# A change to a kernel

A Trainium2 kernel in raw Bass. Each change is traced through the code before it is run; then its result is given, and at the end why.

## The inputs

From the reference program:

~~~python
D_MODEL = 1024
BATCH = 1
SEQ = 512
DEPTH = 2
GRID_W = 64
CTX_LEN = 256
N_EVEN = (DEPTH + 1) // 2
N_ODD = DEPTH // 2
RNN_WIDTH = D_MODEL // 2
LRU_HEADS = 8
LRU_HEAD_DIM = RNN_WIDTH // LRU_HEADS
LRU_CONV = 4
LRU_C = 8.0
LRU_A_MIN = 0.9
LRU_A_MAX = 0.999
HYENA_WIDTH = D_MODEL // 2
HYENA_ORDER = 2
HYENA_SHORT_CONV = 3
FILTER_EMB = 33
FILTER_HIDDEN = 64
HYENA_DECAY_TARGET = 1e-2
HYENA_FAST_PCT = 0.3
HYENA_SLOW_PCT = 1.5
HYENA_SHIFT = 0.05
IN_WIDTH = 2 * RNN_WIDTH + (HYENA_ORDER + 1) * HYENA_WIDTH
CONF_KERNEL = 31
N_EXPERTS = 16
EC_CAPACITY = 2
EXPERT_FF = 1024
N_MOD = 6
EPS = 1e-6
DEPTH_2 = 1
N_MIXERS = 4
MIX_WIDTH = 256
HEAD_DIM = 64
N_HEADS = 4
NORM_EPS = 1e-6
NEG_INF = -1e30
GDN_CONV = 4
GDN_CHUNK = 64
SG_CHUNK = 128
SG_GROUPS = 4
SG_GROUP_DIM = MIX_WIDTH // SG_GROUPS
RWKV_DECAY_RANK = 64
RWKV_A_RANK = 64
RWKV_GN_EPS = 64e-5
RW_WIDTH = 3 * MIX_WIDTH + RWKV_DECAY_RANK + RWKV_A_RANK
NSA_KV_DIM = HEAD_DIM
NSA_CMP_LEN = 32
NSA_SEL_BLOCK = 64
def setup_inputs(seed=0):
    out = dict(first_inputs(seed))
    for name, value in second_inputs(seed + 1).items():
        if name != "x":
            out[name + "_2"] = value
    return out
def setup_inputs(seed=0):
    import zlib
    import numpy as np
    out = dict(_drawn_inputs(seed))
    spreads = {}
    factors = {'conv_a_b': 2.772,
     'lru_br': 51.932,
     'lru_bi': 27.395,
     'conv_b_b': 6.671,
     'filt_freq': 2.904,
     'cf_b1': 8.0,
     'cf_dw_b': 7.293,
     'cf_ln_b': 8.0,
     'cf_b2': 8.0,
     'sg_ln_gain_2': 4.685,
     'sg_ln_bias_2': 32.819,
     'sg_b_s_2': 3.004,
     'rw_w_up_2': 3.293,
     'rw_a0_2': 5.545,
     'rw_k_k_2': 136.26,
     'rw_k_a_2': 3.283,
     'rw_gn_bias_2': 8.0,
     'nsa_cmp_pos_2': 4.99,
     'gdn_norm_2': 2.736,
     'rw_gn_gain_2': 2.978}
    for name, (base, spread) in spreads.items():
        noise = np.random.default_rng([zlib.crc32(name.encode()), seed]).standard_normal(out[name].shape)
        drawn = base * np.exp(spread * noise) if base else spread * noise
        out[name] = jnp.asarray(drawn.astype(out[name].dtype))
    for name, factor in factors.items():
        out[name] = (out[name] * factor).astype(out[name].dtype)
    return out
~~~

## The kernel

This version passes the check below. Parts that the changes do not touch are left out, as marked.

~~~python
import itertools
import math
import numpy as np
import concourse.bass as bass
from concourse import mybir
F32 = mybir.dt.float32
ALU = mybir.AluOpType
ACT = mybir.ActivationFunctionType
AXX = mybir.AxisListType.X
P = 128
T = 512
D = 1024
KD = D // P
# ... lines 14 to 26 left out
GRID_W = 64
CF_K = 31
# ... lines 29 to 63 left out
def shape_constants():
# ... lines 65 to 90 left out
    cd, cm = np.zeros((P, 4, 32)), np.zeros((P, 4, 32))
# ... lines 92 to 107 left out
    rows = [p % 32 == 8 * i + 4 * (np.arange(P)[None, :] // 64) for i in range(4)]
    return np.concatenate(sums + rows + [p // 32 == np.arange(4)[None, :]], 1).astype(np.float32)
def dft_constants():
    half = T // 2
# ... lines 112 to 135 left out
class Kernel:
# ... lines 137 to 139 left out
        sb = lambda name, shape: nc.alloc_sbuf_tensor(name, shape, F32)
# ... lines 141 to 143 left out
        self.H = sb("normed", [P, KD, T])
# ... lines 145 to 156 left out
        self.bank = [nc.alloc_psum_tensor(f"bank{i}", [P, 512], F32) for i in range(8)]
        self.base = -(-nc.sbuf_base // 32) * 32
# ... lines 159 to 163 left out
    def up(self, sem, name=None, step=1):
        s = self.sem(sem)
        self.count[sem] += step
        if name is not None:
            assert name not in self.counted, name
            self.counted[name] = (sem, self.count[sem])
        return s, step
    def at(self, name):
        sem, value = self.known[name] if self.known else ("vector", 1)
        return self.sem(sem), value
    def vec(self, ins, name=None):
        ins.then_inc(*self.up("vector", name))
        self.nc.vector.wait_ge(self.sems["vector"], self.count["vector"])
    def act(self, ins, name=None):
        ins.then_inc(*self.up("scalar", name))
        self.nc.scalar.wait_ge(self.sems["scalar"], self.count["scalar"])
    def mm(self, out, lhsT, rhs, start=True, stop=True):
        return self.nc.tensor.matmul(out, lhsT, rhs, start=start, stop=stop, skip_group_check=True)
# ... lines 182 to 186 left out
    def here_as(self, name, sem):
        self.counted[name] = (sem, self.count[sem])
    def vector_of(self, name, i=0, n=1, parts=P):
        o = VOFF[name] + i
        return self.V[0:parts, o:o + n]
# ... lines 192 to 194 left out
    def blocks(self, name, i):
        return self.a[name][i].rearrange("p (k c) -> p k c", c=P)
class Place:
    def __init__(self, nc, at):
        self.nc, self.next = nc, at
    def sb(self, name, shape):
        t = self.nc.alloc_sbuf_tensor_at(name, shape, F32, offset=self.next)
        self.next += -(-4 * math.prod(shape[1:]) // 32) * 32
        assert self.next <= self.nc.sbuf_usable_end, name
        return t
    def then(self):
        return Place(self.nc, self.next)
# ... lines 207 to 229 left out
def strips_tensor(k, name, c, kd, src, b):
    t = k.nc.tensor
    t.wait_ge(*k.at(f"{name}.sq{c}"))
    for g in range(4):
        ins = k.mm(k.bank[b][32 * g:32 * g + 32, 0:P], k.con("ones", 0, 32), src[:, g * P:(g + 1) * P], c == 0, c == kd - 1)
    ins.then_inc(*k.up("tensor", f"{name}.sum{c}"))
def square_scalar(k, name, c, dst, src, ready, scale=1.0):
    k.nc.scalar.wait_ge(*k.at(ready))
    k.act(k.nc.scalar.activation(dst, src, ACT.Square, scale=scale), f"{name}.sq{c}")
# ... lines 239 to 248 left out
    rows = k.RT[:, i, :] if rows is None else rows
# ... lines 250 to 263 left out
        k.vec(v.scalar_tensor_tensor(out=dst(c), in0=src(c), scalar=k.GA[:, slot, c:c + 1], in1=k.bank[b][:, :],
                                     op0=ALU.mult, op1=ALU.mult), f"{name}.scaled{c}")
def rms_tensor(k, name, kd, n, b=7):
    for c in range(kd):
        k.nc.tensor.wait_ge(*k.at(f"{name}.sq{c}"))
# ... lines 269 to 272 left out
    for _ in stream:
# ... lines 274 to 277 left out
        k.act(k.nc.scalar.activation(dst(c), dst(c), ACT.Identity, bias=shift(c)), f"{name}.shifted{c}")
# ... lines 279 to 284 left out
def project_steps(k, name, sources, free=(None, None)):
    p = k.nc.sync
    for i, src in enumerate(sources):
        last = f"{name}.mm{i - 2}" if i >= 2 else free[i]
        if last:
            p.wait_ge(*k.at(last))
        p.dma_start(k.W[:, i % 2, :, :], src).then_inc(*k.up(f"w{i % 2}", f"{name}.w{i}", 16))
        yield
def project_tensor(k, name, n_chunks, rhs, n, behind=None, ready=None):
    t = k.nc.tensor
    for i in range(n_chunks):
        t.wait_ge(*k.at(f"{name}.w{i}"))
        if i >= 2:
            t.wait_ge(*k.at(f"{name}.out{i - 2}"))
        for c in range(KD):
            if i == 0 and ready:
                t.wait_ge(*k.at(f"{ready}{c}"))
            ins = k.mm(k.bank[i % 2][:, 0:n], k.W[:, i % 2, c, :], rhs(c), c == 0, c == KD - 1)
        ins.then_inc(*k.up("tensor", f"{name}.mm{i}"))
        if behind:
            behind(i)
# ... lines 306 to 309 left out
LOW, UPPER = slice(0, T // 2), slice(T // 2, T)
class Pairs:
    def __init__(self, k, at, name, banks):
        self.w1 = at.sb(name + "_w", [P, 2, KD, P])
        self.s = at.sb(name + "_s", [P, 2, 4, 4, P])
        self.t = at.sb(name + "_t", [P, 4, 4, T // 2])
        self.u = at.sb(name + "_u", [P, 3, T // 2])
        self.w = (k.W, self.w1)
        self.banks = banks
def pairs_sync(k, f, name, sources, free):
    for i in range(len(sources) // 2):
        k.nc.sync.wait_ge(*k.at(f"{name}.d{i - 2}" if i >= 2 else free[i]))
        for e in range(2):
            k.nc.sync.dma_start(f.w[i % 2][:, e, :, :], sources[2 * i + e]).then_inc(*k.up(f"{name}{i % 2}{e}", f"{name}.w{i}.{e}", 16))
        yield
def pairs_tensor(k, f, name, x, n_pairs, behind, ready=None):
    t = k.nc.tensor
    def product(dst, w, y, start=True):
        for c in range(4):
            ins = k.mm(dst, w[:, c, :], y[:, c, :], start and c == 0, c == 3)
        return ins
    for i in range(n_pairs):
        a, b = (k.bank[n] for n in f.banks[i % 2])
        w0, w1 = f.w[i % 2][:, 0, :, :], f.w[i % 2][:, 1, :, :]
        s1, s2, s3, s4 = (f.s[:, i % 2, n, :, :] for n in range(4))
        t1, t2, t3, t4 = (f.t[:, n, :, :] for n in range(4))
# ... lines 336 to 346 left out
        else:
# ... lines 348 to 351 left out
            product(a[:, UPPER], s2, t2, False).then_inc(*k.up("tensor", f"{name}.a{i}"))
            product(b[:, LOW], s1, t1)
            product(b[:, UPPER], s3, t3, False).then_inc(*k.up("tensor", f"{name}.b{i}"))
            t.wait_ge(*k.at(f"{name}.u{i}"))
            product(a[:, LOW], w0[:, 4:8, :], x[:, 4:8, LOW], False).then_inc(*k.up("tensor", f"{name}.c{i}"))
            t.wait_ge(*k.at(f"{name}.c22.{i}"))
            product(b[:, LOW], s4, x[:, 4:8, UPPER], False)
            product(b[:, UPPER], w1[:, 4:8, :], t4, False).then_inc(*k.up("tensor", f"{name}.d{i}"))
# ... lines 360 to 363 left out
def pair_weights_vector(k, f, name, i):
    v = k.nc.vector
    w0, w1, s = f.w[i % 2][:, 0, :, :], f.w[i % 2][:, 1, :, :], f.s[:, i % 2, :, :, :]
    for e in range(2):
        v.wait_ge(*k.at(f"{name}.w{i}.{e}"))
    k.vec(v.tensor_tensor(s[:, 0, :, :], w1[:, 0:4, :], w1[:, 4:8, :], ALU.add))
    k.vec(v.tensor_tensor(s[:, 1, :, :], s[:, 0, :, :], w0[:, 0:4, :], ALU.subtract))
    k.vec(v.tensor_tensor(s[:, 2, :, :], w0[:, 0:4, :], w1[:, 0:4, :], ALU.subtract))
    k.vec(v.tensor_tensor(s[:, 3, :, :], w0[:, 4:8, :], s[:, 1, :, :], ALU.subtract), f"{name}.s{i}")
def pair_inputs_vector(k, f, x):
    v, t = k.nc.vector, f.t
    k.vec(v.tensor_tensor(t[:, 0, :, :], x[:, 0:4, UPPER], x[:, 0:4, LOW], ALU.subtract))
    k.vec(v.tensor_tensor(t[:, 1, :, :], x[:, 4:8, UPPER], t[:, 0, :, :], ALU.subtract))
    k.vec(v.tensor_tensor(t[:, 2, :, :], x[:, 4:8, UPPER], x[:, 0:4, UPPER], ALU.subtract))
    k.vec(v.tensor_tensor(t[:, 3, :, :], x[:, 4:8, LOW], t[:, 1, :, :], ALU.subtract))
# ... lines 379 to 382 left out
    def add(x, y, e, done=None):
# ... lines 384 to 409 left out
def dwconv_vector(k, dst, src, n, wname, w0, stride, ntap, lead, bname=None, b0=0, name=None):
    v, last = k.nc.vector, [j for j in range(ntap) if j != lead][-1]
    bias = None if bname is None else k.vector_of(bname, b0)
# ... lines 413 to 416 left out
    for j in range(ntap):
        d = j - lead
        if d:
            lo, hi = max(0, -d), min(n, n - d)
# ... lines 421 to 436 left out
        k.vec(v.scalar_tensor_tensor(out=tmp3, in0=tmp3, scalar=1.0 / d, in1=tmp2, op0=ALU.add, op1=ALU.mult))
    k.vec(v.scalar_tensor_tensor(out=tmp, in0=tmp3, scalar=1.0, in1=tmp, op0=ALU.add, op1=ALU.mult))
    k.vec(v.tensor_scalar(x, x, 0.0, None, ALU.max))
    k.vec(v.scalar_tensor_tensor(out=x, in0=tmp, scalar=2.0, in1=x, op0=ALU.mult, op1=ALU.add), f"{name}.softplus")
# ... lines 441 to 445 left out
ROWS = [(layer, n) for layer in range(2) for n in range(24)]
NEARLY = 4 * KD
def adaln_sync(k, wm, lo, hi, free=()):
    p, slots = k.nc.sync, wm.shape[1]
    for n in range(lo, hi):
        layer, j = ROWS[n]
        if n - slots >= lo:
            p.wait_ge(*k.at(f"ad.row{n - slots}"))
        elif n - lo < len(free):
            p.wait_ge(*k.at(free[n - lo]))
        src = k.a["w_mod"][layer].rearrange("(k p) c -> k p c", p=P)[j % KD][:, (j // KD) * 2048:(j // KD + 1) * 2048]
        p.dma_start(wm[:, (n - lo) % slots, :], src).then_inc(*k.up(f"wm{lo}_{(n - lo) % slots}", f"ad.w{n}", 16))
        yield
def adaln_tensor(k, wm, cs, lo, hi, rows):
    t, slots = k.nc.tensor, wm.shape[1]
    for n in range(lo, hi):
        g, c = n // KD, n % KD
        t.wait_ge(*k.at(f"ad.w{n}"))
        if c == 0 and g >= 2:
            t.wait_ge(*k.at(f"ad.mods{g - 2}"))
# ... lines 466 to 468 left out
        ins.then_inc(*k.up("tensor", f"ad.row{n}"))
# ... lines 470 to 474 left out
def turned_tensor(k, g, rows):
    k.nc.tensor.wait_ge(*k.at("consts"))
    k.nc.tensor.wait_ge(*k.at(f"ad.rows{g}"))
    for j in range(4):
        ins = k.turn(k.bank[4 + g % 2][:, j * P:(j + 1) * P], rows[:, j * P:(j + 1) * P])
    ins.then_inc(*k.up("tensor", f"ad.turned{g}"))
# ... lines 481 to 491 left out
def rows_vector(k, g, rows):
    k.nc.vector.wait_ge(*k.at(f"ad.row{KD * g + KD - 1}"))
    k.vec(k.nc.vector.tensor_copy(rows[:, :], k.bank[4 + g % 2][:, :]), f"ad.rows{g}")
def mods_vector(k, g):
    v, layer, i = k.nc.vector, g // 3, g % 3
    v.wait_ge(*k.at(f"ad.turned{g}"))
    turned = k.bank[4 + g % 2][:, :].rearrange("p (j q r) -> p q j r", q=4, r=32)
    bias = k.vector_of("b_mod", 48 * layer + 16 * i, 16).rearrange("p (q j) -> p q j", q=4)
# ... lines 500 to 503 left out
    for _ in range(n):
# ... lines 505 to 507 left out
        self.wm = at.sb("wmod", [P, 3, 2048])
        self.w3 = at.sb("filt_w3", [P, 4, RW])
        self.both = at.sb("filt_both", [P, RW])
# ... lines 511 to 521 left out
        at = Place(k.nc, k.base)
# ... lines 523 to 543 left out
        self.wm = k.X[:, :, :].rearrange("p (s c) t -> p s (c t)", s=2)
def filter_loads(k, m):
    s, a, f = k.nc.scalar, k.a, m.filters
    s.dma_start(f.w12[0:FEMB, 0, :], a["filt_w1"]).then_inc(*k.up("filt_w1", "sp.w1", 16))
# ... lines 548 to 569 left out
    for _ in range(count):
# ... lines 571 to 592 left out
    for c, _ in enumerate(rms_tensor(k, "rx", KD, T, 6)):
# ... lines 594 to 596 left out
    for j, _ in enumerate(bins_tensor(k, f, 0)):
# ... lines 598 to 601 left out
    for _ in taps_tensor(k, f, 1):
# ... lines 603 to 605 left out
    t, bank = k.nc.tensor, k.bank
# ... lines 607 to 623 left out
    t, bank = k.nc.tensor, k.bank
# ... lines 625 to 641 left out
def sine_vector(k, ps, layer, dst, name):
# ... lines 643 to 647 left out
    c1 = 6.28125
    k.vec(v.scalar_tensor_tensor(out=dst, in0=q, scalar=-c1, in1=dst, op0=ALU.mult, op1=ALU.add))
    k.vec(v.scalar_tensor_tensor(out=dst, in0=q, scalar=-(2 * math.pi - c1), in1=dst, op0=ALU.mult, op1=ALU.add))
    k.vec(v.tensor_scalar(dst, dst, 3.1415925, -3.1415925, ALU.min, ALU.max), name)
def opening_vector(k, m, f):
    v, bank, SPL = k.nc.vector, k.bank, k.SPL
# ... lines 654 to 702 left out
    v, bank, q, parts = k.nc.vector, k.bank, f.q, f.parts
# ... lines 704 to 721 left out
    k.vec(k.nc.vector.scalar_tensor_tensor(out=dst, in0=src, scalar=k.GA[:, slot, c:c + 1], in1=r, op0=ALU.mult, op1=ALU.mult),
          f"{name}.scaled{c}")
# ... lines 724 to 774 left out
def block_sync(k, n):
    if n >= 2:
        k.nc.sync.wait_ge(*k.at(f"in{n - 2}.mm"))
    k.nc.sync.dma_start(k.W[:, n % 2, :, :], k.blocks("w_in", BLOCKS[n])).then_inc(*k.up(f"w{n % 2}", f"in{n}.w", 16))
# ... lines 779 to 784 left out
        ins = k.mm(k.bank[b][:, :], k.W[:, n % 2, c, :], k.H[:, c, :], c == 0, c == KD - 1)
# ... lines 786 to 792 left out
        ins = k.mm(k.bank[6][:, 0:TC], k.W[:, n % 2, c, :], m.xc[:, c, :], c == 0, c == KD - 1)
# ... lines 794 to 799 left out
def unit_tensor(k, m, u):
    t, bank = k.nc.tensor, k.bank
    c, n, x, _, _ = unit_of(m, u)
# ... lines 803 to 809 left out
    s, bank = k.nc.scalar, k.bank
# ... lines 811 to 829 left out
    k.vec(v.scalar_tensor_tensor(out=s, in0=a, scalar=1.0, in1=s, op0=ALU.add, op1=ALU.mult))
    k.vec(v.scalar_tensor_tensor(out=h, in0=a, scalar=1.0, in1=h, op0=ALU.add, op1=ALU.mult))
# ... lines 832 to 849 left out
    t, bank = k.nc.tensor, k.bank
# ... lines 851 to 863 left out
def hyena_bins_tensor(k, m, o):
    t, bank = k.nc.tensor, k.bank
    t.wait_ge(*k.at("hy.dft"))
    t.wait_ge(*k.at(f"hy{o}.time3"))
    for j in range(NT):
        if j >= 2:
            t.wait_ge(*k.at(f"hy{o}.product{j - 2}"))
# ... lines 871 to 876 left out
    v, bank, kf, sd = k.nc.vector, k.bank, m.kf, m.sd
# ... lines 878 to 889 left out
def hyena_back_tensor(k, m, o):
    t, bank = k.nc.tensor, k.bank
    t.wait_ge(*k.at("hy.idft"))
    t.wait_ge(*k.at(f"hy{o}.product{NT - 1}"))
# ... lines 894 to 899 left out
def hyena_out_vector(k, m, o, c):
    v, z, b = k.nc.vector, m.pr[:, 8 + c, :], k.bank[c]
    front, back = z[:, 0:T // 2], z[:, T - 1:T // 2 - 1:-1]
    bias = k.vector_of("filt_bias", 4 * o + c)
    v.wait_ge(*k.at(f"hy{o}.back{c}"))
    k.vec(v.scalar_tensor_tensor(out=front, in0=front, scalar=bias, in1=b[:, 0:TC], op0=ALU.mult, op1=ALU.add))
    k.vec(v.scalar_tensor_tensor(out=back, in0=back, scalar=bias, in1=b[:, 0:TC], op0=ALU.mult, op1=ALU.add))
# ... lines 907 to 911 left out
def out_sync(k, m, experts):
    p = k.nc.sync
    for i in range(KD):
        if i == 3:
# ... lines 916 to 918 left out
            p.wait_ge(*k.at(f"hy1.product{NT - 1}"))
# ... lines 920 to 922 left out
        p.dma_start(out_weights(k, m, i % 3), k.blocks("w_out", i)).then_inc(*k.up(f"wo{i % 3}", f"wo.w{i}", 16))
def out_half_tensor(k, m, i, q):
    for c in range(4 * q, 4 * q + 4):
        ins = k.mm(k.bank[4 + i % 4][:, :], out_weights(k, m, i % 3)[:, c, :], m.pr[:, 4 + c, :], c == 0, c == KD - 1)
# ... lines 927 to 950 left out
        k.vec(v.scalar_tensor_tensor(out=k.X[:, i, :], in0=k.bank[4 + i % 4][:, :], scalar=k.MOD[:, 0, 16 + i, 0:1],
                                     in1=k.X[:, i, :], op0=ALU.mult, op1=ALU.add), f"wo.out{i}")
ROWS_BEHIND = (5, 7, 9, 11, 13, 14, 15)
ROWS_WITH = {7: 1, 9: 1, 11: 1, 13: 1, 15: 1, 16: 1, 17: 2, 18: 1}
def mixer0_sync(k, m, experts):
    p, a = k.nc.sync, k.a
    all_steps(adaln_sync(k, m.filters.wm, 0, KD))
    rows = adaln_sync(k, m.filters.wm, KD, 2 * KD, [f"ad.row{n}" for n in (6, 7, 5)])
    for _ in range(3):
        next(rows)
    p.wait_ge(*k.at("lru.clear"))
    p.dma_start(m.gw[0:64, :, 0:64], a["lru_w"][0]).then_inc(*k.up("lru_w0", "lru.w0", 16))
    p.dma_start(m.gw[64:128, :, 64:128], a["lru_w"][1]).then_inc(*k.up("lru_w1", "lru.w1", 16))
# ... lines 964 to 966 left out
    p.wait_ge(*k.at(f"ad.row{2 * KD - 1}"))
    p.dma_start(m.fw[:, :, :], a["dft"].rearrange("p (k t) -> p k t", k=2)).then_inc(*k.up("dft", "hy.dft", 16))
    p.dma_start(m.inv[:, :, :], a["idft"].rearrange("p (k t) -> p k t", k=8)).then_inc(*k.up("idft", "hy.idft", 16))
    rows = adaln_sync(k, m.wm, 2 * KD, NEARLY)
# ... lines 971 to 976 left out
        for _ in range(ROWS_WITH.get(n, 0)):
            next(rows)
    all_steps(rows)
    p.wait_ge(*k.at(f"ad.row{NEARLY - 1}"))
    p.dma_start(k.X[:, :, :], a["x_fm"].rearrange("p (k t) -> p k t", k=KD)).then_inc(*k.up("x_in", "x.again", 16))
    out_sync(k, m, experts)
def mixer0_tensor(k, m, experts):
# ... lines 984 to 987 left out
    t.wait_ge(*k.at(f"mx.shifted{KD - 1}"))
    t.wait_ge(*k.at("lru.w0"))
    t.wait_ge(*k.at("lru.w1"))
    rows = adaln_tensor(k, m.wm, k.cs, 2 * KD, NEARLY, k.mrow)
# ... lines 992 to 1024 left out
    rows = adaln_vector(k, 2 * KD, NEARLY)
# ... lines 1026 to 1088 left out
        L, at = f"_{layer}", Place(k.nc, k.base)
        self.layer, self.name = layer, f"e{layer}"
        ring = at.sb("experts" + L, [P, NRING - 2, 4, FF])
# ... lines 1092 to 1094 left out
        self.sl = at.sb("slots" + L, [P, NT, NE])
# ... lines 1096 to 1101 left out
        self.gate = at.sb("gate" + L, [P, 2, 2])
# ... lines 1103 to 1119 left out
        up = [(i, q, e, j) for i in range(NPAIR) for e in range(2) for j in range(2) for q in (1, 3)]
# ... lines 1121 to 1130 left out
def unit_sync(k, m, n, h=None):
    i, q, e, j = m.order[n]
    dst = m.ring[n % NRING]
    if q == 2:
        src = k.a["exp_w2"][m.layer].rearrange("i f j p (k c) -> i f j p k c", k=4)[i, e, j]
    else:
        src = k.a[f"exp_w{q}"][m.layer].rearrange("e j p (k f) -> e j p k f", k=4)[2 * i + e, j]
    if h is None:
        k.nc.sync.dma_start(dst, src).then_inc(*k.up(f"ring{n % NRING}", f"{m.name}.w{n}", 16))
    else:
        c = slice(2 * h, 2 * h + 2)
        k.nc.sync.dma_start(dst[:, c, :], src[:, c, :]).then_inc(*k.up(f"half{h}{n % 2}", f"{m.name}.w{n}.{h}", 16))
# ... lines 1143 to 1175 left out
def route_sums_tensor(k, m, c, squares):
    t, b = k.nc.tensor, k.bank[2]
    t.wait_ge(*k.at(f"{m.name}.n.sq{c}"))
# ... lines 1179 to 1185 left out
        ins = k.mm(b[:, P:P + NE], k.con("ones"), m.sh[:, :], False, True)
    ins.then_inc(*k.up("tensor", f"{m.name}.n.sum{c}"))
def route_tensor(k, m):
    t, bank, name = k.nc.tensor, k.bank, m.name
# ... lines 1190 to 1194 left out
        ins = k.turn(bank[2][0:NE, n * P:(n + 1) * P], m.pb[:, n, :])
# ... lines 1196 to 1202 left out
    ins.then_inc(*k.up("tensor", f"{name}.slots"))
# ... lines 1204 to 1213 left out
    s, bank, name = k.nc.scalar, k.bank, m.name
# ... lines 1215 to 1225 left out
def route_vector(k, m):
    v, bank, name, SM = k.nc.vector, k.bank, m.name, k.SM
# ... lines 1228 to 1252 left out
    v.wait_ge(*k.at(f"{name}.slots"))
# ... lines 1254 to 1271 left out
        ins = k.mm(b[:, 0:NE + 1], picked(m, i)[:, n, :, :].rearrange("p e c -> p (e c)"), m.told[:, n, :], n == 0, n == NT - 1)
# ... lines 1273 to 1298 left out
def gather_tensor(k, m, i, h):
    t, b = k.nc.tensor, k.bank[6 + h]
    t.wait_ge(*k.at(f"{m.name}.gate{i}" if i else f"{m.name}.pick0"))
# ... lines 1302 to 1304 left out
        dst = b[:, (c % 4) * P:(c % 4 + 1) * P]
# ... lines 1306 to 1311 left out
def gather_scalar(k, m, i, h):
    k.nc.scalar.wait_ge(*k.at(f"{m.name}.gather{i}.{h}"))
    for c in range(4 * h, 4 * h + 4):
        k.act(k.nc.scalar.activation(m.xs[:, c, :], k.bank[6 + h][:, (c % 4) * P:(c % 4 + 1) * P], ACT.Identity,
                                     bias=k.MOD[:, m.layer, 24 + c, 0:1], scale=k.GA[:, 2, c:c + 1]),
# ... lines 1317 to 1342 left out
    t, bank = k.nc.tensor, k.bank
    t.wait_ge(*k.at(f"{m.name}.hs{i}.{e}"))
    for c in range(4):
        ins = k.turn(bank[2 + e][:, c * P:(c + 1) * P], m.hs[:, e, c * P:(c + 1) * P])
    ins.then_inc(*k.up("tensor", f"{m.name}.hidden{i}.{e}"))
def hidden_scalar(k, m, i, e):
    k.nc.scalar.wait_ge(*k.at(f"{m.name}.hidden{i}.{e}"))
    k.act(k.nc.scalar.copy(m.hst[:, e, :, :], fm3(k.bank[2 + e][:, :], 4)), f"{m.name}.hst{i}.{e}")
# ... lines 1351 to 1365 left out
        k.vec(v.scalar_tensor_tensor(out=k.X[:, c, :], in0=scatter_bank(k, i, c)[:, :], scalar=k.MOD[:, m.layer, 40 + c, 0:1],
                                     in1=k.X[:, c, :], op0=ALU.mult, op1=ALU.add), f"{m.name}.add{i}.{c}")
# ... lines 1368 to 1387 left out
def down_scalar(k, m, i, f):
    k.nc.scalar.wait_ge(*k.at(f"{m.name}.down{i}.{f}.1"))
    k.act(k.nc.scalar.copy(m.yy[:, 512 * f:512 * f + 512], k.bank[f][:, :]))
    for c in range(4 * f, 4 * f + 4):
        k.here_as(f"{m.name}.yy{i}.{c}", "scalar")
def down_part_scalar(k, m, i, f, g):
    o = 512 * f + 256 * g
    k.nc.scalar.wait_ge(*k.at(f"{m.name}.down{i}.{f}.1.{g}"))
    k.act(k.nc.scalar.copy(m.yy[:, o:o + 256], k.bank[1 + g][:, 0:256]))
    for c in range(o // P, o // P + 2):
        k.here_as(f"{m.name}.yy{i}.{c}", "scalar")
def experts_tensor(k, m, behind):
# ... lines 1400 to 1428 left out
    behind(0)
    behind(1)
    down_part_tensor(k, m, i, 1, 0, 1)
    scatter_tensor(k, m, i, range(4, 6))
    behind(2)
    behind(3)
    down_part_tensor(k, m, i, 1, 1, 1)
    behind(4)
    behind(5)
    scatter_tensor(k, m, i, range(6, KD))
    behind(6)
    behind(7)
# ... lines 1441 to 1458 left out
            scatter_vector(k, m, i - 1, range(4, KD))
        else:
            places_vector(k, m, 0)
        give_vector(k, m, i)
    if ahead:
        ahead()
    scatter_vector(k, m, NPAIR - 1)
    fence(k, m.name, "vector")
def experts_scalar(k, m, behind):
    s = k.nc.scalar
    route_scalar(k, m)
    gather_scalar(k, m, 0, 0)
    gather_scalar(k, m, 0, 1)
    for i in range(NPAIR):
        up_scalar(k, m, i, 0)
        up_scalar(k, m, i, 1)
        hidden_scalar(k, m, i, 0)
        if i + 1 < NPAIR:
            gather_scalar(k, m, i + 1, 0)
        hidden_scalar(k, m, i, 1)
        if i + 1 < NPAIR:
            gather_scalar(k, m, i + 1, 1)
        if i + 1 < NPAIR:
            down_scalar(k, m, i, 0)
            down_scalar(k, m, i, 1)
    root_table_scalar(k)
    down_scalar(k, m, i, 0)
    for c in range(KD):
        if c in (2, 4):
            down_part_scalar(k, m, i, 1, c // 2 - 1)
        behind(c, f"{m.name}.add{NPAIR - 1}.{c}")
    fence(k, m.name, "scalar")
# ... lines 1491 to 1528 stand in the diff
    next(rows)
    spread_tensor(k, "cm", 2)
    for c in range(KD):
        strips_tensor(k, "cn", c, KD, k.H[:, c, :], 6)
        if c % 2:
            next(rows)
    next(rows)
    spread_tensor(k, "cn", 7)
    next(rows)
    def squares(i):
        if i == 0:
            all_steps(rows)
        for c in (2 * i - 2, 2 * i - 1) if i else ():
            route_sums_tensor(k, experts, c, m.y[:, c, :])
    pairs_tensor(k, m.fast, "c2", k.H, KD // 2, squares, "cf.ready")
    squares(KD // 2)
    fence(k, "layer1", "tensor")
def mixer1_scalar(k, m):
# ... lines 1547 to 1555 stand in the diff
    strips_scalar(k, "cn")
    for c in range(KD):
        s.wait_ge(*k.at(f"cf.normed{c}"))
        k.act(s.activation(k.H[:, c, :], m.y[:, c, :], ACT.Silu, bias=k.vector_of("cf_ln_b", c), scale=k.vector_of("cf_ln_g", c)),
              f"cf.ready{c}")
    root_table_scalar(k)
    for i in range(1, KD // 2 + 1):
        if i < KD // 2:
            pair_scalar(k, m.fast, "c2", i)
        for c in (2 * i - 2, 2 * i - 1):
# ... lines 1566 to 1591 stand in the diff
    rows_vector(k, 4, m.rows)
    v.wait_ge(*k.at("cm.spread"))
    for c in range(KD):
        k.vec(v.tensor_tensor(m.y[:, c, :], m.y[:, c, :], bank[2][:, :], ALU.add), f"cf.centred{c}")
    strips_vector(k, "cn", KD, 6)
    v.wait_ge(*k.at("cn.spread"))
    for c in range(KD):
        k.vec(v.tensor_tensor(m.y[:, c, :], m.y[:, c, :], bank[7][:, :], ALU.mult), f"cf.normed{c}")
    mods_vector(k, 4)
    rows_vector(k, 5, m.rows)
    k.vec(v.tensor_tensor(k.SM[:, 0:8], k.MOD[:, 1, 16:24, 0], k.vector_of("cf_b2", 0, 8), ALU.mult))
    k.vec(v.tensor_tensor(k.X[:, :, :], k.X[:, :, :], k.SM[:, 0:8].unsqueeze(2).broadcast_to([P, KD, T]), ALU.add))
    v.wait_ge(*k.at(f"cf.ready{KD - 1}"))
    v.wait_ge(*k.at(f"ad.row{len(ROWS) - 1}"))
    pair_inputs_vector(k, m.fast, k.H)
    pair_weights_vector(k, m.fast, "c2", 1)
    for i in range(KD // 2):
        pair_vector(k, m.fast, "c2", i, lambda c: k.MOD[:, 1, 16 + c, 0:1], i == KD // 2 - 1)
        if i == 0:
            mods_vector(k, 5)
            router_vector(k, experts)
    fence(k, "layer1", "vector")
class Second:
    def __init__(self, k):
        at = Place(k.nc, k.base)
        self.pj = at.sb("proj2", [P, NPROJ, T])
        self.sl = at.sb("proj2_small", [96, T])
        self.ys = at.sb("mixer_out", [P, 8, T])
        self.rt = at.sb("head_roots", [P, 2, P])
        self.heads = at.sb("heads", [P, 644])
        f = at.then()
        self.fw = f.sb("fast_w", [P, 2, 2, KD, P])
# ... lines 1624 to 1626 left out
        sg = at.then()
# ... lines 1628 to 1631 left out
        d = at.then()
# ... lines 1633 to 1637 left out
        n = Place(k.nc, at.next + 8192)
# ... lines 1639 to 1652 left out
        self.fast = Pairs(k, at.then(), "w3", ((0, 1), (4, 5)))
        self.gates = Gates(k, self)
        self.mix = self.pj[:, 0:KD, :]
        self.wm = self.pj[:, 8:12, :].rearrange("p (s k) t -> p s (k t)", s=2).rearrange("p s (k c) -> p s k c", c=P)
        self.sg = self.pj[:, 12:20, :].rearrange("p (s q) t -> p s q t", s=2)
NPAIRS = NPROJ // 2
def fast_sync(k, m):
    p = k.nc.sync
    for i in range(NPAIRS):
        if i >= 2:
            p.wait_ge(*k.at(f"w2.d{i - 2}"))
        for e in range(2):
            p.dma_start(m.fw[:, i % 2, e, :, :], k.blocks("w_in_2", 2 * i + e)).then_inc(
                *k.up(f"fw{i % 2}{e}", f"w2.w{i}.{e}", 16))
def fast_tensor(k, m):
    t, H = k.nc.tensor, k.H
    def product(dst, w, x, start=True):
        for c in range(4):
            ins = k.mm(dst, w[:, c, :], x[:, c, :], start and c == 0, c == 3)
        return ins
    b11, b12, b21, b22 = H[:, 0:4, LOW], H[:, 0:4, UPPER], H[:, 4:8, LOW], H[:, 4:8, UPPER]
    t1, t2, t3, t4 = (m.ft[:, n, :, :] for n in range(4))
    for i in range(NPAIRS):
        a, b = k.bank[2 * (i % 2)], k.bank[2 * (i % 2) + 1]
        w0, w1 = m.fw[:, i % 2, 0, :, :], m.fw[:, i % 2, 1, :, :]
        s1, s2, s3, s4 = (m.fs[:, i % 2, n, :, :] for n in range(4))
        for e in range(2):
            t.wait_ge(*k.at(f"w2.w{i}.{e}"))
        if i == 0:
            for c in range(KD):
                t.wait_ge(*k.at(f"n2.out{c}"))
                ins = k.mm(a[:, :], w0[:, c, :], H[:, c, :], c == 0, c == KD - 1)
            ins.then_inc(*k.up("tensor", "w2.first0"))
            for c in range(KD):
                ins = k.mm(b[:, :], w1[:, c, :], H[:, c, :], c == 0, c == KD - 1)
# ... lines 1688 to 1692 left out
        product(a[:, LOW], w0[:, 0:4, :], b11)
        t.wait_ge(*k.at(f"w2.s{i}"))
        product(a[:, UPPER], s2, t2, False).then_inc(*k.up("tensor", f"w2.a{i}"))
        product(b[:, LOW], s1, t1)
        product(b[:, UPPER], s3, t3, False).then_inc(*k.up("tensor", f"w2.b{i}"))
        t.wait_ge(*k.at(f"w2.u{i}"))
        product(a[:, LOW], w0[:, 4:8, :], b21, False).then_inc(*k.up("tensor", f"w2.c{i}"))
        t.wait_ge(*k.at(f"w2.c22.{i}"))
        product(b[:, LOW], s4, b22, False)
        product(b[:, UPPER], w1[:, 4:8, :], t4, False).then_inc(*k.up("tensor", f"w2.d{i}"))
def fast_scalar(k, m):
    s, early = k.nc.scalar, early_scalar(k, m)
    s.wait_ge(*k.at("small.mm"))
    k.act(s.copy(m.sl[:, :], k.bank[6][0:96, :]), "small.raw")
    for i in range(1, NPAIRS):
# ... lines 1708 to 1711 left out
        k.act(s.copy(m.fu[:, 1 + i % 2, :], a[:, LOW]), f"w2.p{i}")
        next(early, None)
        s.wait_ge(*k.at(f"w2.c{i}"))
        k.act(s.copy(m.pj[:, 2 * i, LOW], a[:, LOW]), f"w2.c11.{i}")
def fast_sums_vector(k, m, i):
    v = k.nc.vector
    w0, w1, s = m.fw[:, i % 2, 0, :, :], m.fw[:, i % 2, 1, :, :], m.fs[:, i % 2, :, :, :]
    for e in range(2):
        v.wait_ge(*k.at(f"w2.w{i}.{e}"))
    k.vec(v.tensor_tensor(s[:, 0, :, :], w1[:, 0:4, :], w1[:, 4:8, :], ALU.add))
    k.vec(v.tensor_tensor(s[:, 1, :, :], s[:, 0, :, :], w0[:, 0:4, :], ALU.subtract))
    k.vec(v.tensor_tensor(s[:, 2, :, :], w0[:, 0:4, :], w1[:, 0:4, :], ALU.subtract))
    k.vec(v.tensor_tensor(s[:, 3, :, :], w0[:, 4:8, :], s[:, 1, :, :], ALU.subtract), f"w2.s{i}")
def fast_vector(k, m):
    v, H, ft, early = k.nc.vector, k.H, m.ft, early_vector(k, m)
    u2 = m.fu[:, 0, :]
    k.vec(v.tensor_tensor(ft[:, 0, :, :], H[:, 0:4, UPPER], H[:, 0:4, LOW], ALU.subtract))
    k.vec(v.tensor_tensor(ft[:, 1, :, :], H[:, 4:8, UPPER], ft[:, 0, :, :], ALU.subtract))
    k.vec(v.tensor_tensor(ft[:, 2, :, :], H[:, 4:8, UPPER], H[:, 0:4, UPPER], ALU.subtract))
    k.vec(v.tensor_tensor(ft[:, 3, :, :], H[:, 4:8, LOW], ft[:, 1, :, :], ALU.subtract))
# ... lines 1732 to 1753 left out
def early_vector(k, m):
    v, PJ, SL, SM = k.nc.vector, m.pj, m.sl, k.SM
    x, t1, t2, t3, lw = SL[0:4, :], m.vv[0:4, 0, :], m.vv[0:4, 1, :], m.kv[0:4, 0, :], m.kv[:, 1, :]
# ... lines 1757 to 1820 left out
def gates_sync(k, g):
    p = k.nc.sync
    for j in range(FAST):
        p.wait_ge(*k.at(f"gates.mm{j - 2}" if j >= 2 else "small.mm"))
        p.dma_start(k.W[:, j % 2, :, :], k.blocks("w_in_2", ORDER[j])).then_inc(*k.up(f"w{j % 2}", f"gates.w{j}", 16))
    for i in range(NFAST):
        p.wait_ge(*k.at(f"gates.d{i - 2}" if i >= 2 else f"gates.mm{FAST - 1}" if i else "inverse.vector"))
        for e in range(2):
            p.dma_start(g.w[i % 2][:, e, :, :], k.blocks("w_in_2", ORDER[FAST + 2 * i + e])).then_inc(
                *k.up(f"gates_w{i % 2}{e}", f"gates.pw{i}.{e}", 16))
    p.wait_ge(*k.at(f"gates.d{NFAST - 2}"))
    for j in range(LATE, len(ORDER)):
        p.dma_start(g.block(k, j), k.blocks("w_in_2", ORDER[j])).then_inc(*k.up(f"gates_w0{j % 2}", f"gates.w{j}", 16))
def gate_tensor(k, g, j):
# ... lines 1835 to 1840 left out
    elif j >= 2:
        t.wait_ge(*k.at(f"gates.open{j - 2}"))
# ... lines 1843 to 1848 left out
def gate_pair_tensor(k, g, i):
    t, H, a, b = k.nc.tensor, k.H, k.bank[3], k.bank[7]
    w0, w1 = g.w[i % 2][:, 0, :, :], g.w[i % 2][:, 1, :, :]
    def product(dst, w, x, start=True):
        for c in range(4):
            ins = k.mm(dst, w[:, c, :], x[:, c, :], start and c == 0, c == 3)
        return ins
    for e in range(2):
        t.wait_ge(*k.at(f"gates.pw{i}.{e}"))
    t.wait_ge(*k.at(f"gates.c11.{i - 1}" if i else f"gates.open{FAST - 2}"))
# ... lines 1859 to 1861 left out
    product(a[:, UPPER], g.s[:, 1, :, :], g.t[1], False).then_inc(*k.up("tensor", f"gates.a{i}"))
    yield
    t.wait_ge(*k.at(f"gates.rows{i - 1}" if i else f"gates.open{FAST - 1}"))
    product(b[:, LOW], g.s[:, 0, :, :], g.t[0])
    yield
    product(b[:, UPPER], g.s[:, 2, :, :], g.t[2], False).then_inc(*k.up("tensor", f"gates.b{i}"))
    yield
    t.wait_ge(*k.at(f"gates.u{i}"))
    product(a[:, LOW], w0[:, 4:8, :], H[:, 4:8, LOW], False).then_inc(*k.up("tensor", f"gates.c{i}"))
    yield
    t.wait_ge(*k.at(f"gates.c22.{i}"))
    t.wait_ge(*k.at(f"gates.s4.{i}"))
    product(b[:, LOW], g.s[:, 3, :, :], H[:, 4:8, UPPER], False)
    yield
    product(b[:, UPPER], w1[:, 4:8, :], g.t[3], False).then_inc(*k.up("tensor", f"gates.d{i}"))
# ... lines 1877 to 1884 left out
def open_scalar(k, g, j):
    s, row = k.nc.scalar, g.rows[:, j % 2, :]
# ... lines 1887 to 1890 left out
    s.dma_start(k.a["gates"][j], row).then_inc(*k.up(f"gate{j % 2}", f"gates.stored{j}", 16))
def open_pair_scalar(k, g, i):
# ... lines 1893 to 1896 left out
    for e in range(2):
        s.dma_start(k.a["gates"][j + e], g.rows[:, e, :]).then_inc(*k.up(f"gate{e}", f"gates.stored{j + e}", 16))
# ... lines 1899 to 1933 left out
def gate_sum_vector(k, g, i, n):
    v, s = k.nc.vector, g.s
    w0, w1 = g.w[i % 2][:, 0, :, :], g.w[i % 2][:, 1, :, :]
# ... lines 1937 to 2566 left out
UNITS = [(n // 2, n % 2, 2 * (n % 3)) for n in range(2 * NT)]
FIRST = ((0, 2), (1, 5))
NBANKS = (1, 2, 5, 6)
def keys_tensor(k, m):
# ... lines 2571 to 2583 left out
    t.wait_ge(*k.at("ky.w1"))
# ... lines 2585 to 2651 left out
def scores_tensor(k, m, n):
    t, bank = k.nc.tensor, k.bank
    c, hp, _ = UNITS[n]
    n1, n2, _ = blocks_of(m, c)
# ... lines 2656 to 2658 left out
    if n == 2:
        for j in range(LATE, len(ORDER)):
            t.wait_ge(*k.at(f"gates.open{j}"))
    for e, r in enumerate(HALVES):
        k.mm(score_banks(k, n, e)[0][:, 0:n1 * P], q[r, :], m.ks[r, 0:n1 * P])
    for e, r in enumerate(HALVES):
        _, b, o = score_banks(k, n, e)
# ... lines 2666 to 2679 left out
def mixed_tensor(k, m, n):
    t, bank = k.nc.tensor, k.bank
    c, hp, u = UNITS[n]
    blocks = blocks_of(m, c)[2]
# ... lines 2684 to 2690 left out
def attention_tensor(k, m, filler):
# ... lines 2692 to 2700 left out
    for n in range(1, last + 1):
# ... lines 2702 to 2704 left out
        elif n + 1 == last:
            t.wait_ge(*k.at("mg.w0"))
# ... lines 2707 to 2792 left out
def merge_sync(k, m):
# ... lines 2794 to 2796 left out
    for c in range(KD):
        if c >= 2:
            p.wait_ge(*k.at(f"mg.y{c - 2}.3"))
        p.dma_start(m.wm[:, c % 2, :, :], k.blocks("w_branch", c)).then_inc(*k.up(f"merge_w{c % 2}", f"mg.w{c}", 16))
# ... lines 2801 to 2817 left out
def merge_vector(k, m):
    v = k.nc.vector
    for c in range(KD):
        row, sg = m.mix[:, c, :], m.sg[:, c % 2, :, :]
# ... lines 2822 to 2871 left out
def second_scalar(k, m):
# ... lines 2873 to 2887 left out
    s.dma_start(m.cw[:, :, :], a["cmp_w1"].rearrange("p (j h) -> p j h", j=32)).then_inc(*k.up("cmp_w1", "ky.w1", 16))
# ... lines 2889 to 2914 left out
def two_sums_tensor(k, e, c):
    t = k.nc.tensor
    t.wait_ge(*k.at(f"n1.sq{c}"))
# ... lines 2918 to 2971 left out
def build(nc, a, known):
# ... lines 2973 to 3004 left out
    p.wait_ge(*k.at(f"{experts1.name}.slots"))
    p.dma_start(k.W[:, 0, :, 0:96], a["w_small"].rearrange("p (k c) -> p k c", c=96)).then_inc(*k.up("w0", "ws", 16))
# ... lines 3007 to 3069 left out
def program(make, shapes):
    known, nc = {}, None
    for _ in range(2):
# ... lines 3073 to 3075 left out
        for layer in range(2):
            a[f"rows{layer}"] = nc.dram_tensor(f"token_rows{layer}", (T, D), F32, kind="Internal").ap()
# ... lines 3078 to 3090 left out
~~~

## The check

Each version is built for the chip and then run in the instruction-level simulator with its race detector on. The run must end, and the outputs must be finite and agree with the reference within bounds. A version can fail by a data race, a semaphore race, a deadlock, NaN or inf, wrong values, a read of memory that it has not written, or a refusal by the build. The simulator fills memory that was never written with NaN and refuses most reads of bytes that still belong to an earlier tile.

## Change 1, to the kernel above

~~~diff
--- before.py
+++ after.py
@@ -1491,38 +1491,143 @@
 class Conformer:
     def __init__(self, k):
         at = Place(k.nc, k.base)
-        self.wm = at.sb("cf_wmod", [P, 14, 2048])
+        self.wm = at.sb("cf_wmod", [P, 8, 2048])
+        low, at = at.then(), Place(k.nc, k.base + 14 * 8192)
+        self.fast = Pairs(k, low, "c2", ((0, 1), (6, 7)))
+        self.q = low.sb("cf_parts", [P, T])
+        self.v = low.sb("cf_value", [P, T])
+        assert low.next <= at.next
         self.y = at.sb("cf_y", [P, KD, T])
         self.gs = at.sb("cf_sig", [P, T])
         self.u = at.sb("cf_in", [P, T])
         self.rows = at.sb("cf_rows", [P, 512])
-        self.fast = Pairs(k, Place(k.nc, k.base + 8 * 8192), "c2", ((0, 1), (6, 7)))
+SEVEN = (1, 2, 3, 5, 6, 7)
+EXPAND_BANKS = ((6, 7), (0, 1))
+def expand_sync(k, m):
+    for i in range(KD):
+        if i >= 2:
+            k.nc.sync.wait_ge(*k.at(f"c1.d{i - 2}"))
+        for e in range(2):
+            k.nc.sync.dma_start(m.fast.w[i % 2][:, e, :, :], k.blocks("cf_w1", i + KD * (1 - e))).then_inc(
+                *k.up(f"c1{i % 2}{e}", f"c1.w{i}.{e}", 16))
+        yield
+def expand_tensor(k, m, behind):
+    t, f, x = k.nc.tensor, m.fast, k.H
+    def product(dst, w, y, start=True):
+        for c in range(4):
+            ins = k.mm(dst, w[:, c, :], y[:, c, :], start and c == 0, c == 3)
+        return ins
+    for i in range(KD):
+        a, b = (k.bank[n] for n in EXPAND_BANKS[i % 2])
+        w0, w1 = f.w[i % 2][:, 0, :, :], f.w[i % 2][:, 1, :, :]
+        s1, s2, s3, s4 = (f.s[:, i % 2, n, :, :] for n in range(4))
+        t1, t2, t3, t4 = (f.t[:, n, :, :] for n in range(4))
+        for e in range(2):
+            t.wait_ge(*k.at(f"c1.w{i}.{e}"))
+        if i >= 2:
+            t.wait_ge(*k.at(f"c1.gate{i - 2}"))
+            t.wait_ge(*k.at(f"c1.out{i - 2}"))
+        if i in SEVEN:
+            product(a[:, LOW], w0[:, 0:4, :], x[:, 0:4, LOW])
+            t.wait_ge(*k.at(f"c1.s{i}"))
+            product(a[:, UPPER], s2, t2, False).then_inc(*k.up("tensor", f"c1.a{i}"))
+            product(b[:, LOW], s1, t1)
+            product(b[:, UPPER], s3, t3, False).then_inc(*k.up("tensor", f"c1.b{i}"))
+            t.wait_ge(*k.at(f"c1.p{i}"))
+            product(a[:, LOW], w0[:, 4:8, :], x[:, 4:8, LOW], False).then_inc(*k.up("tensor", f"c1.c{i}"))
+            t.wait_ge(*k.at(f"c1.q{i}"))
+            product(b[:, LOW], s4, x[:, 4:8, UPPER], False)
+            product(b[:, UPPER], w1[:, 4:8, :], t4, False).then_inc(*k.up("tensor", f"c1.d{i}"))
+        else:
+            for c in range(KD):
+                if i == 0:
+                    t.wait_ge(*k.at(f"c0.shifted{c}"))
+                ins = k.mm(a[:, :], w0[:, c, :], x[:, c, :], c == 0, c == KD - 1)
+            ins.then_inc(*k.up("tensor", f"c1.a{i}"))
+            for c in range(KD):
+                ins = k.mm(b[:, :], w1[:, c, :], x[:, c, :], c == 0, c == KD - 1)
+            ins.then_inc(*k.up("tensor", f"c1.d{i}"))
+        behind(i)
+def expand_scalar(k, m):
+    s, f, gs = k.nc.scalar, m.fast, m.gs
+    for i in range(KD):
+        a, b = (k.bank[n] for n in EXPAND_BANKS[i % 2])
+        bias = k.vector_of("cf_b1", KD + i)
+        s.wait_ge(*k.at(f"c1.a{i}"))
+        if i in SEVEN:
+            k.act(s.copy(f.u[:, 1:3, :].rearrange("p e t -> p (e t)"), a[:, :]), f"c1.p{i}")
+            s.wait_ge(*k.at(f"c1.b{i}"))
+            k.act(s.copy(m.q[:, :], b[:, :]), f"c1.q{i}")
+            s.wait_ge(*k.at(f"c1.c{i}"))
+            s.wait_ge(*k.at(f"c1.mult{i - 1}"))
+            k.act(s.activation(gs[:, LOW], a[:, LOW], ACT.Sigmoid, bias=bias))
+            s.wait_ge(*k.at(f"c1.open{i}"))
+            k.act(s.activation(gs[:, UPPER], gs[:, UPPER], ACT.Sigmoid, bias=bias), f"c1.gate{i}")
+        else:
+            if i:
+                s.wait_ge(*k.at(f"c1.mult{i - 1}"))
+            k.act(s.activation(gs[:, :], a[:, :], ACT.Sigmoid, bias=bias), f"c1.gate{i}")
+def expand_vector(k, m):
+    v, f, u, gs = k.nc.vector, m.fast, m.u, m.gs
+    rows, half = T // GRID_W, (CF_K - 1) // 2
+    tap = lambda d, c: k.vector_of("cf_dw_w", (half + d) * KD + c)
+    v.wait_ge(*k.at(f"c0.shifted{KD - 1}"))
+    pair_inputs_vector(k, f, k.H)
+    pair_weights_vector(k, f, "c1", 1)
+    for i in range(KD):
+        y, bias = m.y[:, i, :], k.vector_of("cf_b1", i)
+        a, b = (k.bank[n] for n in EXPAND_BANKS[i % 2])
+        if i in SEVEN:
+            v.wait_ge(*k.at(f"c1.p{i}"))
+            k.vec(v.tensor_tensor(f.u[:, 0, :], f.u[:, 1, :], f.u[:, 2, :], ALU.add))
+            v.wait_ge(*k.at(f"c1.q{i}"))
+            k.vec(v.tensor_tensor(m.v[:, UPPER], m.q[:, LOW], m.q[:, UPPER], ALU.add))
+            k.vec(v.tensor_tensor(m.v[:, UPPER], m.v[:, UPPER], f.u[:, 0, :], ALU.add))
+        if i and i + 1 in SEVEN:
+            pair_weights_vector(k, f, "c1", i + 1)
+        v.wait_ge(*k.at(f"c1.d{i}"))
+        if i in SEVEN:
+            k.vec(v.tensor_tensor(gs[:, UPPER], f.u[:, 0, :], b[:, LOW], ALU.add), f"c1.open{i}")
+            k.vec(v.tensor_tensor(m.v[:, LOW], f.u[:, 0, :], b[:, UPPER], ALU.add), f"c1.out{i}")
+        v.wait_ge(*k.at(f"c1.gate{i}"))
+        k.vec(v.scalar_tensor_tensor(out=u[:, :], in0=m.v[:, :] if i in SEVEN else b[:, :], scalar=bias, in1=gs[:, :],
+                                     op0=ALU.add, op1=ALU.mult), f"c1.mult{i}")
+        if i not in SEVEN:
+            k.here_as(f"c1.out{i}", "vector")
+        k.vec(v.tensor_scalar(y, u[:, :], tap(0, i), k.vector_of("cf_dw_b", i), ALU.mult, ALU.add))
+        for d in range(-(rows - 1), rows):
+            if d:
+                lo, hi = max(0, -d * GRID_W), min(T, T - d * GRID_W)
+                k.vec(v.scalar_tensor_tensor(out=y[:, lo:hi], in0=u[:, lo + d * GRID_W:hi + d * GRID_W], scalar=tap(d, i),
+                                             in1=y[:, lo:hi], op0=ALU.mult, op1=ALU.add), f"cm.sq{i}" if d == rows - 1 else None)
 def mixer1_sync(k, m, experts):
-    rows, slots = adaln_sync(k, m.wm, NEARLY, len(ROWS)), m.wm.shape[1]
-    for i, _ in enumerate(project_steps(k, "c1", [k.blocks("cf_w1", c + KD * q) for c in range(KD) for q in range(2)])):
-        if i < slots:
+    rows = adaln_sync(k, m.wm, NEARLY, len(ROWS))
+    for i, _ in enumerate(expand_sync(k, m)):
+        for _ in range(2 if i < 4 else 0):
             next(rows)
-    blocks = pairs_sync(k, m.fast, "c2", [k.blocks("cf_w2", c) for c in range(KD)], (f"c1.mm{2 * KD - 1}", f"ad.row{NEARLY + 13}"))
+    blocks = pairs_sync(k, m.fast, "c2", [k.blocks("cf_w2", c) for c in range(KD)], (f"c1.d{KD - 2}", f"c1.d{KD - 1}"))
+    next(blocks)
     next(blocks)
     all_steps(rows)
     router_sync(k, experts)
     unit_sync(k, experts, 0)
-    k.nc.sync.wait_ge(*k.at(f"ad.row{NEARLY + 7}"))
-    for n in range(2, 5):
+    for n in range(1, 5):
+        k.nc.sync.wait_ge(*k.at(f"ad.row{NEARLY + KD + 2 * n - 1}"))
         unit_sync(k, experts, n)
-    next(blocks)
-    k.nc.sync.wait_ge(*k.at(f"ad.row{len(ROWS) - 1}"))
-    unit_sync(k, experts, 1)
+        if n == 3:
+            next(blocks)
     all_steps(blocks)
 def mixer1_tensor(k, m, experts):
     t, bank = k.nc.tensor, k.bank
     spread_tensor(k, "c0", 2)
     rows = adaln_tensor(k, m.wm, k.cs, NEARLY, len(ROWS), m.rows)
     def means(i):
-        if i % 2 and i > 1:
-            strips_tensor(k, "cm", i // 2 - 1, KD, m.y[:, i // 2 - 1, :], 3)
-    project_tensor(k, "c1", 2 * KD, lambda c: k.H[:, c, :], T, means, "c0.shifted")
-    for _ in range(KD):
+        if i >= 2:
+            strips_tensor(k, "cm", i - 2, KD, m.y[:, i - 2, :], 3)
+    expand_tensor(k, m, means)
+    for c in range(KD):
+        if c == 2:
+            strips_tensor(k, "cm", KD - 2, KD, m.y[:, KD - 2, :], 3)
         next(rows)
     strips_tensor(k, "cm", KD - 1, KD, m.y[:, KD - 1, :], 3)
     next(rows)
@@ -1547,9 +1652,7 @@
     s = k.nc.scalar
     strips_scalar(k, "c0")
     modulate_scalar(k, "c0", lambda c: k.MOD[:, 1, c, 0:1], lambda c: k.H[:, c, :])
-    for i in range(KD):
-        s.wait_ge(*k.at(f"c1.out{2 * i + 1}"))
-        k.act(s.activation(m.gs[:, :], m.gs[:, :], ACT.Sigmoid), f"cf.gate{i}")
+    expand_scalar(k, m)
     root_table_scalar(k)
     for c in range(KD):
         square_scalar(k, "cn", c, k.H[:, c, :], m.y[:, c, :], f"cf.centred{c}")
@@ -1566,26 +1669,11 @@
             square_scalar(k, "e1.n", c, m.y[:, c, :], k.X[:, c, :], f"c2.out{c}")
     fence(k, "layer1", "scalar")
 def mixer1_vector(k, m, experts):
-    v, bank, u, gs = k.nc.vector, k.bank, m.u, m.gs
+    v, bank = k.nc.vector, k.bank
     gain_vector(k, 0, "norm1_g", 8, 1, 8)
     strips_vector(k, "c0", KD, 3)
     modulated_vector(k, "c0", "c0", 2, lambda c: k.X[:, c, :], 0, lambda c: k.H[:, c, :])
-    rows, half = T // GRID_W, (CF_K - 1) // 2
-    tap = lambda d, c: k.vector_of("cf_dw_w", (half + d) * KD + c)
-    for i in range(KD):
-        y = m.y[:, i, :]
-        v.wait_ge(*k.at(f"c1.mm{2 * i}"))
-        k.vec(v.tensor_scalar(u[:, :], bank[0][:, :], k.vector_of("cf_b1", i), None, ALU.add), f"c1.out{2 * i}")
-        v.wait_ge(*k.at(f"c1.mm{2 * i + 1}"))
-        k.vec(v.tensor_scalar(gs[:, :], bank[1][:, :], k.vector_of("cf_b1", KD + i), None, ALU.add), f"c1.out{2 * i + 1}")
-        v.wait_ge(*k.at(f"cf.gate{i}"))
-        k.vec(v.tensor_tensor(u[:, :], u[:, :], gs[:, :], ALU.mult))
-        k.vec(v.tensor_scalar(y, u[:, :], tap(0, i), k.vector_of("cf_dw_b", i), ALU.mult, ALU.add))
-        for d in range(-(rows - 1), rows):
-            if d:
-                lo, hi = max(0, -d * GRID_W), min(T, T - d * GRID_W)
-                k.vec(v.scalar_tensor_tensor(out=y[:, lo:hi], in0=u[:, lo + d * GRID_W:hi + d * GRID_W], scalar=tap(d, i),
-                                             in1=y[:, lo:hi], op0=ALU.mult, op1=ALU.add), f"cm.sq{i}" if d == rows - 1 else None)
+    expand_vector(k, m)
     v.wait_ge(*k.at(f"cm.sum{KD - 1}"))
     k.vec(v.tensor_scalar(k.RT[:, 0, :], bank[3][:, 0:P], -1.0 / D, None, ALU.mult))
     apart_vector(k, "cm")
~~~

### Trace

1. The diff, hunk by hunk.
- `Conformer`: `wm` goes from 14 slots to 8. `Pairs` keeps its base, `q` and `v` are new, and `y`, `gs`, `u`, `rows` are placed at `k.base + 14 * 8192`.
- `expand_sync`: weights into `f.w`, semaphores `c1{i%2}{e}`.
- `expand_tensor`: banks (6,7) and (0,1), seven products for i in `SEVEN`, eight-chunk direct products for i = 0 and 4.
- `expand_scalar`: `f.u[1:3]`, `q`, `gs`. `expand_vector`: `f.t`, `f.s`, `f.u[0]`, `m.v`, `u`, `y`.
- `mixer1_sync`: two rows per step, both `free` names changed, expert units 1 to 4 guarded by rows.
- `mixer1_tensor`: the `cm` strips move. `mixer1_scalar` and `mixer1_vector` lose their old loops.

2. Space. `wm` ends at base+65536. `Pairs` takes 8192 + 16384 + 16384 + 3072 = 44032, so it ends at 109568. `q` and `v` take 2048 each, ending at 113664, under the asserted 114688. `y` starts at 114688, as when 14 slots of 8192 preceded it. Nothing overlaps, and `Pairs` no longer lies over `wm`.

3. Algebra for i in `SEVEN`. `w0` is block i+KD (gate) and `w1` is block i (value). With A11 = w0[0:4], A12 = w0[4:8], A21 = w1[0:4], A22 = w1[4:8]: s1 = A21+A22, s2 = s1−A11, s3 = A11−A21, s4 = A12−s2. The inputs are t1 = B12−B11, t2 = B22−t1, t3 = B22−B12, t4 = B21−t2. Bank a holds A11·B11 and s2·t2, and `f.u[0]` is their sum U. Then a[LOW] gains A12·B21, which is C11, the gate on low tokens. b[LOW] = s1t1 + s4·B22, so `gs[UPPER]` = U + b[LOW] = C12. b[UPPER] = s3t3 + A22·t4, so `v[LOW]` = C21. `v[UPPER]` = q[LOW]+q[UPPER]+U = C22, with q copied before the later additions. Gate bias is `KD + i`, value bias `i`. For direct trips, a is the gate and b the value. The values agree.

4. PSUM flags. Does the unstarted a[UPPER] add to stale data? The Trainium skill's PSUM page states that a first matmul clears the written bits of the whole bank on its quadrants, and unflagged writes then overwrite where the bit is clear. a[LOW] starts with `start=True`, so a[UPPER] overwrites, and the second a[LOW] product accumulates. Bank b behaves alike. Only one `start` occurs per bank and trip, so no partial sum loses its bits.

5. Bank collisions. i=1: a is bank 0, b is bank 1. Scalar copies bank 0 after `c1.a1` while TensorE writes bank 1. TensorE returns to bank 0 only after `c1.p1`. Scalar copies bank 1 after `c1.b1` while TensorE writes bank 0, and TensorE returns to bank 1 after `c1.q1`. The sigmoid reads bank 0 after `c1.c1`. Vector reads bank 1 after `c1.d1`. Trip 3 waits `c1.gate1` (behind both scalar reads) and `c1.out1` (the last read of b).
Direct trip 4: `here_as("c1.out4")` stands right after `mult4`, so trip 6 waits for the read of bank 7. `cm` uses bank 3, and the adaln rows banks 4 and 5. Bank 6 for `cn` comes after `cf.centred`, which follows vector's trip 7. No two engines meet in a bank.

6. `gs`, `f.u`, `q`. Can scalar overwrite `f.u[1:3]` or `q` of trip 2 during vector's reads? Before leaving trip 2, scalar waited `c1.open2`, which vector issues after both reads. `gs[LOW]` in trip i waits `c1.mult{i-1}`. Vector writes `gs[UPPER]` after its own mult of i−1, having waited `c1.gate{i-1}`. Scalar's in-place sigmoid on UPPER waits `c1.open{i}`. `m.v` is touched by Vector only, and `k.vec` waits after each instruction, which covers the same-engine hazard the Trainium skill describes for VectorE.

7. `f.s` and weights. s1 is made before the loop into slot 1, s2 in vector trip 1 (slot 0, not read before), s3 in trip 2 (slot 1, whose reader ended by `c1.d1`, waited in trip 1). Trip 3 skips 4. Trip 4 makes s5 after `c1.d3`, trip 5 makes s6 into slot 0, last read in trip 2, and trip 6 makes s7. Each of the six has a producer. Weight slot i%2 is refilled for i+2 after `c1.d{i}`, which depends on `c1.s{i}` and so on vector's read. Each `c1{i%2}{e}` semaphore has one DMA in flight: 16, 32, 48, 64. Vector's wait on `w{i}` precedes `s{i}`, hence the next increment, so no later increment can meet it.

8. Deadlock. Trip 1: TensorE issues a, b and waits `p1`; scalar gives `p1` after `a1` and `q1` after `b1`; TensorE gives `c1`, `d1`; scalar waits `mult0` and `open1`; vector reaches `open1` after `d1` and `gate1` afterwards. Does vector's s2 inside trip 1 close a circle? It needs `c1.w2`, issued after `c1.d0`, which TensorE has passed. In the middle, s6 in trip 5 needs `c1.d4`, also passed. `behind(2)` waits `cm.sq0`, needing only trip 0. Trip 7 puts strip 5, then strip 6 follows two rows and strip 7 the loop: the order 0 to 7 is kept, with start at 0.

9. Adaln slots. Rows 32–39 fill slots 0–7 in sync trips 0 to 3. Rows 40–47 wait `ad.row{n-8}`, and TensorE supplies those after expansion. The sync queue first waits `c1.d6` and `c1.d7`, which need no further sync work. `k.W` (trip 6) and `w1` (trip 7) are free exactly then. Pair 2 waits `c2.d0`, whose weights and rows are already issued.

10. Expert units. The old guards (`ad.row33` only before unit 0, `ad.row39` before 2–4, `ad.row47` before 1, whose old slots 0 and 1 carried rows 46 and 47) are consistent with unit 0 outside `wm` and unit n in slots 2n−2 and 2n−1. New slots 0 and 1 carry rows 40 and 41, and unit 1 waits NEARLY+8+1 = row 41. Unit 2 waits 43, unit 3 waits 45, unit 4 waits 47. Each matches its slots. The exact `ring` list is left out.

11. Earlier tenants. The `f.t` and `f.s` writes follow `c0.shifted7`, which depends on TensorE's `c0` work. TensorE matmuls complete in program order per the Trainium skill, so older ring reads are done. Sync now writes `w1` at base+65536 and slots 2 and 3 before any `c1` wait. Previously slots 0 and 1 were also written with no `c1` wait, so whatever orders the sync queue against layer 0 sits in left-out lines of `build`. The printed lines show no hole particular to the new addresses, but cannot confirm the cover.

12. Later reuse. `H` is overwritten by scalar squares after `cf.centred`, hence after `c1.d7`. `f.t` is rewritten for `c2` after vector waited `c1.d7`. No printed line still names `c1.mm` or `cf.gate`. Operands: each new vector instruction has at most one PSUM input, and all are fp32. The semaphores lose six `wm` names and gain four.

13. Weighing. No fault is found in algebra, buffers, banks or queues. The riskiest new access is the early load of `w1` and of `wm` slots 2 and 3 over layer 0's ring, whose guard is not printed. Of the printed accesses, the riskiest is the refill of a bank pair in trip i+2, closed by `t.wait_ge(*k.at(f"c1.gate{i - 2}"))` and its `c1.out` partner. The forecast is a pass.

Verdict before the run: it passes the check (chance of passing: 83 in 100).

### Result

The version passed the check. It also gave the right result on a Trainium2 chip.

## Why change 1 passed

A near version failed with a data race:

~~~text
PsumBankConflict: PSUM bank conflict (core 0): DVE READ(bank0) and the earlier PE WRITE(bank0) both use PSUM bank 0, partitions 0-31, and nothing orders them: the earlier instruction is PE instruction #1951 and engine DVE is only synchronized with PE instructions through #1939.
Prior Instruction I-9167 :  PE Matmult out=[dt.float32@bank0_set:[[512, 128], [1, 256]]] in=[dt.float32@normed_set+3584:[[4096, 128], [1, 256]], dt.float32@c2_w_92_set+896:[[2048, 128], [1, 128]]] start_tensor_calc=False stop_tensor_calc=True tile_size=(128, 128) tile_position=(0, 0)  update:S[tensor]++1
[cut]
~~~

From that version to this one:

~~~diff
--- before.py
+++ after.py
@@ -1556,5 +1556,5 @@
         s.wait_ge(*k.at(f"c1.a{i}"))
         if i in SEVEN:
-            k.act(s.copy(f.u[:, 1 + i % 2, :], a[:, LOW]), f"c1.p{i}")
+            k.act(s.copy(f.u[:, 1:3, :].rearrange("p e t -> p (e t)"), a[:, :]), f"c1.p{i}")
             s.wait_ge(*k.at(f"c1.b{i}"))
             k.act(s.copy(m.q[:, :], b[:, :]), f"c1.q{i}")
@@ -1580,5 +1580,5 @@
         if i in SEVEN:
             v.wait_ge(*k.at(f"c1.p{i}"))
-            k.vec(v.tensor_tensor(f.u[:, 0, :], f.u[:, 1 + i % 2, :], a[:, UPPER], ALU.add))
+            k.vec(v.tensor_tensor(f.u[:, 0, :], f.u[:, 1, :], f.u[:, 2, :], ALU.add))
             v.wait_ge(*k.at(f"c1.q{i}"))
             k.vec(v.tensor_tensor(m.v[:, UPPER], m.q[:, LOW], m.q[:, UPPER], ALU.add))
~~~

The weak point is the first product bank `a` inside a trip of `SEVEN`. TensorE waits only on `c1.p{i}`, then writes `a[:, LOW]` again. Any other reader of that bank must be finished by then.

In this version scalar alone reads it: `s.copy(f.u[:, 1:3, :].rearrange("p e t -> p (e t)"), a[:, :])` takes both halves before it raises `c1.p{i}`. Vector forms `f.u[:, 0, :]` from SBUF. The next scalar read of the bank waits on `c1.c{i}`.

The near version copied only `a[:, LOW]`, and vector read `a[:, UPPER]` itself after `c1.p{i}`. The same increment released TensorE. Its message shows this: PE #1951 writes bank 0 from `normed` offset 3584 = 7 × 512, the last chunk of the `c1.c{i}` product. DVE is synchronized through #1939, twelve matmuls earlier, the end of `c1.a{i}` (4 for s1·t1, 4 for s3·t3, 4 for the write). That DVE read is the old sum: in the near version's expansion vector reads bank 0 nowhere else.

The columns differ, but the message counts the whole bank. The Trainium skill's PSUM page agrees: a TensorE write and a VectorE read in one bank × quadrant collide even at disjoint columns. The near version on a chip: not run.

The trace in hindsight. The forecast was right. Step 5 decided it, listing scalar as the reader of bank 0, with TensorE held by `c1.p1` and vector reading only bank 1. It did not say outright that the sum comes from `f.u[:, 1, :]` and `f.u[:, 2, :]`, which is the point the near version broke. Recounted: 8192 + 16384 + 16384 + 3072 = 44032, the end at 113664 against 114688, and the guards at rows 41, 43, 45 and 47. Step 11 rested on left-out lines of `build`, and step 10 on the unprinted `ring` list. The pass settles both for the simulator: no race was reported on the early loads or the expert units.

To carry over. When a matmul sequence adds to a PSUM bank again after its partial result is taken out, check that the increment it waits on follows every engine's read of that bank, other columns included.
